# A change to a kernel

A Trainium2 kernel in Tile for eight cores. Each change is traced through the code before it is run; then its result is given, and at the end why.

## The inputs

From the reference program:

~~~python
D_MODEL = 2048
BATCH = 1
SEQ = 256
DEPTH = 1
N_META = 16
D_MIX = D_MODEL
D_SC = D_MIX // 2
D_CF = D_MIX - D_SC
SC_WIDTH = 3
CF_WIDTH = 31
D_IN = 3 * D_SC + 2 * D_CF
D_FF = 5632
FFN_RES_SCALE = 0.5
EPS = 1e-6
kernel_name = "hymba_parallel_shortconv_conformer_macaron"
_drawn_inputs = setup_float32
def setup_float32(seed: int = 0) -> dict:
    key = jax.random.key(0)
    ks = jax.random.split(key, 24)
    f32 = jnp.float32
    nrm = lambda k, shape, scale: (jax.random.normal(k, shape, f32) * scale).astype(f32)
    gain = lambda k, shape: 1.0 + 0.05 * jax.random.normal(k, shape, f32)
    L = DEPTH
    return {
        "x": jax.random.normal(ks[0], (BATCH, SEQ, D_MODEL), f32),
        "meta_tokens": nrm(ks[1], (N_META, D_MODEL), 1.0),
        "ffn1_norm": gain(ks[2], (L, D_MODEL)),
        "ffn1_w_gate": nrm(ks[3], (L, D_MODEL, D_FF), D_MODEL ** -0.5),
        "ffn1_w_up": nrm(ks[4], (L, D_MODEL, D_FF), D_MODEL ** -0.5),
        "ffn1_w_down": nrm(ks[5], (L, D_FF, D_MODEL), D_FF ** -0.5),
        "mix_norm": gain(ks[6], (L, D_MODEL)),
        "w_in": nrm(ks[7], (L, D_MODEL, D_IN), D_MODEL ** -0.5),
        "b_in": nrm(ks[8], (L, D_IN), 0.02),
        "conv_sc_w": nrm(ks[9], (L, SC_WIDTH, D_SC), SC_WIDTH ** -0.5),
        "conv_cf_w": nrm(ks[10], (L, CF_WIDTH, D_CF), CF_WIDTH ** -0.5),
        "conv_cf_b": nrm(ks[11], (L, D_CF), 0.02),
        "ln_cf_g": gain(ks[12], (L, D_CF)),
        "ln_cf_b": nrm(ks[13], (L, D_CF), 0.02),
        "w_out": nrm(ks[14], (L, D_MIX, D_MODEL), D_MIX ** -0.5),
        "ffn2_norm": gain(ks[15], (L, D_MODEL)),
        "ffn2_w_gate": nrm(ks[16], (L, D_MODEL, D_FF), D_MODEL ** -0.5),
        "ffn2_w_up": nrm(ks[17], (L, D_MODEL, D_FF), D_MODEL ** -0.5),
        "ffn2_w_down": nrm(ks[18], (L, D_FF, D_MODEL), D_FF ** -0.5),
        "final_norm": gain(ks[19], (D_MODEL,)),
    }
def setup_float32(seed=0):
    import zlib
    import numpy as np
    out = dict(_drawn_inputs(seed))
    spreads = {}
    factors = {'b_in': 2.828, 'conv_cf_b': 4.561, 'ln_cf_g': 2.959, 'ln_cf_b': 8.0, 'ffn2_norm': 3.503}
    for name, (base, spread) in spreads.items():
        noise = np.random.default_rng([zlib.crc32(name.encode()), seed]).standard_normal(out[name].shape)
        drawn = base * np.exp(spread * noise) if base else spread * noise
        out[name] = __import__('jax').numpy.asarray(drawn.astype(out[name].dtype))
    for name, factor in factors.items():
        out[name] = (out[name] * factor).astype(out[name].dtype)
    return out
def setup_inputs():
    return {k: jnp.asarray(v).astype(jnp.bfloat16) for k, v in setup_float32(0).items()}
~~~

## The kernel

This version passes the check below.

~~~python
from concourse import mybir
import concourse.bass as bass
import concourse.masks as masks
C = ("core_a", "core_b", "hbm")
G = [list(range(8))]
EPS = 1e-6
def input_shard_spec():
    col = (None, None, C)
    return {
        "x": col, "meta_tokens": (None, C), "ffn1_norm": (None, C),
        "ffn1_w_gate": col, "ffn1_w_up": col, "ffn1_w_down": col,
        "ffn2_w_gate": col, "ffn2_w_up": col, "ffn2_w_down": col,
        "w_out": col, "conv_sc_w": col, "conv_cf_w": col,
        "conv_cf_b": (None, C), "ln_cf_g": (None, C), "ln_cf_b": (None, C),
        "mix_norm": (None, C), "ffn2_norm": (None, C), "final_norm": (C,),
    }
def kernel(tc, ins, outs):
    nc = tc.nc
    bf = mybir.dt.bfloat16
    f32 = mybir.dt.float32
    AF = mybir.ActivationFunctionType
    OP = mybir.AluOpType
    ET = mybir.EngineType
    out = outs[0][:].flatten_outer_dims()
    T, TO, NM = 272, 256, 16
    V, A, P, PE, SP = nc.vector, nc.scalar, nc.gpsimd, nc.tensor, nc.sync
    ins = {k: v[:] for k, v in ins.items()}
    x = ins["x"][0]
    meta = ins["meta_tokens"]
    pid_s = nc.sync.partition_id()
    with (
        tc.sbuf_pool(name="sb", bufs=1) as sb,
        tc.sbuf_pool(name="tmp", bufs=2) as tmp,
        tc.psum_pool(name="pacc", bufs=5) as pacc,
        tc.psum_pool(name="ptp", bufs=1) as ptp,
        tc.psum_pool(name="pfin", bufs=2) as pfin,
    ):
        def st(shape, dt, name, tag=None):
            return sb.tile(shape, dt, name=name, tag=tag or name)
        def acc():
            return pacc.tile([128, 512], f32, name="acc")
        def tp(shape=(128, 512), dt=f32):
            return ptp.tile(list(shape), dt, name="tp")
        hA1 = [st([128, 8, T], bf, f"hA1_{j}") for j in range(6)]
        hA2 = [t[:, :, 0:TO] for t in hA1]
        xg1 = [st([128, 8, T], bf, f"xg1_{i}") for i in range(2)]
        xg2 = [t[:, :, 0:TO] for t in xg1]
        fin = [st([128, 8, 130], f32, f"fin_{i}") for i in range(2)]
        yA = [t[:, :, 0:TO // 2].bitcast(bf) for t in fin]
        stA = [st([128, 8, 4], f32, f"st_{i}") for i in range(4)]
        shared = [t[:] for t in hA1 + xg1 + fin + stA]
        with (
            tc.collective(replica_groups=G, shared_outs=shared, sems=27) as cc,
            tc.manual_schedule(engines={ET.PE, ET.SP, ET.DVE, ET.Activation, ET.Pool}),
        ):
            sems = list(cc.sems)
            def gather(dst, src, pattern="R p f -> S p R f"):
                s = sems.pop(0)
                inc = cc.remote_dma_broadcast_einops(dst, src, remote_sem=s, repeat=pattern)
                cc.wait_inc(s, inc, acquire=[dst])
            hist = []
            def dep(d, on):
                tc.add_manual_dep(
                    d.ins, on.ins.name,
                    mybir.DependencyInfo(mybir.DependencyClass.Sync, mybir.DependencyReason.DATA),
                    reason="pace")
            def wl(o, i, us=1.0, after=None):
                d = nc.sync.dma_start(out=o, in_=i)
                if after is not None:
                    dep(d, after)
                ahead = 0.0
                for prev, c in reversed(hist):
                    if ahead >= 2.4:
                        dep(d, prev)
                        break
                    ahead += c
                hist.append((d, us))
            xn = st([128, 2, 256], bf, "xn")
            xm = st([16, 256], bf, "xm")
            vA = st([2, 128], bf, "vA")
            vB = st([45, 128], bf, "vB")
            row = lambda n: ins[n].rearrange("o (k p) -> (o k) p", p=128)
            nc.sync.dma_start(out=xn[:], in_=x.rearrange("(t p) d -> p t d", p=128))
            nc.scalar.dma_start(out=vA[:], in_=row("ffn1_norm"))
            nc.scalar.dma_start(out=xm[:], in_=meta)
            def gu_load(pref, tagA):
                g = ins[pref + "_w_gate"][0].rearrange("(k p) f -> p k f", p=128)
                u = ins[pref + "_w_up"][0].rearrange("(k p) f -> p k f", p=128)
                gA = st([128, 16, 320], bf, pref + "gA", tagA + "g")
                uA = st([128, 16, 320], bf, pref + "uA", tagA + "u")
                gB = st([128, 16, 384], bf, pref + "gB", "gB") if pref == "ffn1" else None
                uB = st([128, 16, 384], bf, pref + "uB", "uB") if pref == "ffn1" else None
                return g, u, gA, uA, gB, uB
            W1 = gu_load("ffn1", "A1")
            def ldA(W, a, b, after=None):
                g, u, gA, uA, _, _ = W
                wl(gA[:, a:b], g[:, a:b, 0:320], 0.98, after)
                wl(uA[:, a:b], u[:, a:b, 0:320], 0.98, after)
            def ldB(W, a, b, after=None):
                g, u, _, _, gB, uB = W
                wl(gB[:, a:b], g[:, a:b, 320:704], 1.2, after)
                wl(uB[:, a:b], u[:, a:b, 320:704], 1.2, after)
            wl(W1[2][:, 0:2], W1[0][:, 0:2, 0:320], 0.5)
            wl(W1[2][:, 2:4], W1[0][:, 2:4, 0:320], 0.5)
            wl(W1[3][:, 0:4], W1[1][:, 0:4, 0:320], 0.98)
            mh = st([128, 4], f32, "mh")
            V.memset(mh[:], -0.5)
            jk = tmp.tile([128, 256], bf, name="jk")
            A.activation(jk[:, 0:4], mh[:], AF.Silu)
            A.dma_start(out=vB[0:2, :], in_=row("mix_norm"))
            A.dma_start(out=vB[2:4, :], in_=row("ffn2_norm"))
            A.dma_start(out=vB[9:40, :], in_=ins["conv_cf_w"][0])
            A.dma_start(out=vB[40:43, :], in_=ins["conv_sc_w"][0])
            A.dma_start(out=vB[43:44, :], in_=ins["ln_cf_g"])
            A.dma_start(out=vB[44:45, :], in_=ins["ln_cf_b"])
            bv = ins["b_in"].rearrange("o (g c) -> (o g) c", g=5)
            nc.sync.dma_start(out=vB[4:9, :], in_=bv[:, bass.ds(pid_s * 128, 128)])
            def down_load(pref):
                wd = ins[pref + "_w_down"][0].rearrange("(R f) c -> R f c", R=8)
                d = [st([128, 4, 256], bf, f"{pref}d0", "d0")]
                d += [st([128, 8, 256], bf, f"{pref}d{j + 1}", f"d{j + 1}") for j in range(5)]
                hv = wd[:, 0:64].rearrange("(k e) f c -> e f k c", e=2)
                wl(d[0][0:64], hv[0], 0.4)
                wl(d[0][64:128], hv[1], 0.4)
                for j in range(5):
                    v = wd[:, 64 + 128 * j:192 + 128 * j].rearrange("R p c -> p R c")
                    wl(d[j + 1][:, 0:4], v[:, 0:4], 0.8)
                    wl(d[j + 1][:, 4:8], v[:, 4:8], 0.8)
                return d
            idb = st([128, 128], bf, "idb")
            masks.make_identity(nc, idb[:])
            idf = st([128, 128], f32, "idf")
            masks.make_identity(nc, idf[:])
            onesf = st([128, 128], f32, "onesf")
            V.memset(onesf[:], 1.0)
            onesc = st([128, 1], bf, "onesc")
            V.memset(onesc[:], 1.0)
            onesb = st([1, 128], bf, "onesb")
            V.memset(onesb[:], 1.0)
            own = [st([128, 3], f32, f"own_{i}") for i in range(3)]
            for o in own:
                V.memset(o[:], 0.0)
            zp = st([128, 32 + T], bf, "zp")
            V.memset(zp[:, 0:32], 0.0)
            def powr(o):
                P.tensor_tensor(o, o, mh[:, 0:o.shape[1]], op=OP.pow)
            wz = st([128, T], bf, "wz")
            V.memset(wz[:], 0.0)
            wu = acc()
            def busy(n):
                for _ in range(n):
                    PE.matmul(wu[:, 0:T], wz[:, 0:128], wz[:], start=True, stop=True)
            busy(8)
            t = tp((128, 2), bf)
            PE.transpose(t[:], vA[:], idb[0:2, 0:2])
            g1c = st([128, 2], f32, "g1c")
            V.tensor_copy(g1c[:], t[:])
            xres = st([128, 2, T], f32, "xres")
            tt = []
            for i in range(2):
                t = pfin.tile([128, T], bf, name="pf")
                for h in range(2):
                    PE.transpose(t[:, 16 + 128 * h:144 + 128 * h], xn[:, h, i * 128:(i + 1) * 128], idb[:])
                PE.transpose(t[:, 0:16], xm[:, i * 128:(i + 1) * 128], idb[0:16, 0:16])
                xs = tmp.tile([128, T], bf, name="xs")
                last = V.tensor_scalar(xs[:], t[:], g1c[:, i:i + 1], None, op0=OP.mult)
                gather(xg1[i][:], xs[:])
                tt.append(t)
            busy(18)
            for h in range(2):
                A.activation(jk[:], xn[:, h, :], AF.Square, scale=2048 ** -0.5, accum_out=own[0][:, h:h + 1])
            A.activation(jk[0:16], xm[:], AF.Square, scale=2048 ** -0.5, accum_out=own[0][0:16, 2:3])
            V.tensor_scalar(own[0][:], own[0][:], EPS / 8, None, op0=OP.add)
            gather(stA[0][:, :, 0:3], own[0][:])
            wm1 = st([128, 16, 128], bf, "wmix1")
            wm2 = st([128, 16, 128], bf, "wmix2")
            def mixcopy(W, wm, a, b):
                V.tensor_copy(wm[:, a:b, 0:64], W[2][:, a:b, 0:64])
                V.tensor_copy(wm[:, a:b, 64:128], W[3][:, a:b, 0:64])
            vc = st([128, 45], f32, "vc")
            xresg = st([128, 2, T], f32, "xresg")
            hg = st([128, 2], f32, "hg")
            hb = st([128, 1], f32, "hb")
            id2 = st([128, 128], f32, "id2")
            dgc = st([128, 34, 128], bf, "dgc")
            def small_vectors():
                for i in range(2):
                    V.tensor_copy(xres[:, i, :], tt[i][:])
                t = tp((128, 45), bf)
                PE.transpose(t[:], vB[:], idb[0:45, 0:45])
                V.tensor_copy(vc[:], t[:])
                for i in range(2):
                    V.tensor_scalar(xresg[:, i, :], xres[:, i, :], vc[:, i:i + 1], None, op0=OP.mult)
                V.tensor_scalar(hg[:], vc[:, 0:2], 0.5, None, op0=OP.mult)
                V.tensor_scalar(hb[:], vc[:, 8:9], 0.5, None, op0=OP.mult)
                V.tensor_scalar(id2[:], idf[:], 2.0, None, op0=OP.mult)
                for k in range(16, 34):
                    A.activation(dgc[:, k, :], idb[:], AF.Copy, scale=vc[:, 9 + k:10 + k])
            wl(W1[2][:, 4:8], W1[0][:, 4:8, 0:320], 0.98)
            wl(W1[3][:, 4:8], W1[1][:, 4:8, 0:320], 0.98, last)
            for q in range(2, 4):
                ldA(W1, 4 * q, 4 * q + 4)
            for q in range(4):
                ldB(W1, 4 * q, 4 * q + 4)
            D1 = down_load("ffn1")
            Wi = st([128, 5, 2, 8, 128], bf, "Wi")
            wiv = ins["w_in"][0].rearrange("(r i p) (g c) -> p g i r c", i=2, p=128, g=5)
            def ldWi(order, after=None):
                for g, i in order:
                    wl(Wi[:, g, i], wiv[:, g, i, :, bass.ds(pid_s * 128, 128)], 1.46, after)
            ldWi(((3, 0), (4, 0), (3, 1)))
            bcf = st([1, 128], bf, "bcf")
            nc.sync.dma_start(out=bcf[:], in_=ins["conv_cf_b"])
            Wo = st([128, 16, 256], bf, "Wo")
            wov = ins["w_out"][0].rearrange("(k p) c -> p k c", p=128)
            W2 = gu_load("ffn2", "A2")
            CH = ((128, 0), (128, 128), (16, 256))
            CH2 = CH[:2]
            def stat_mm(t, src, chunks, m):
                for c in (0, 2, 1) if len(chunks) == 3 else (0, 1):
                    n, c0 = chunks[c]
                    PE.matmul(t[0:n, c:c + 1], src[:, m, c0:c0 + n], onesc[:], start=m == 0 and c == 0,
                              stop=m == 1 and c == 1)
            def stat_send(t, chunks, o, dst):
                si = V.tensor_scalar(o[:, 0:2], t[:, 0:2], EPS / 8, None, op0=OP.add)
                if len(chunks) > 2:
                    si = V.tensor_scalar(o[0:16, 2:3], t[0:16, 2:3], EPS / 8, None, op0=OP.add)
                nch = len(chunks)
                gather(dst[:, :, 0:nch], o[:, 0:nch])
                return si
            def stat_sum(src, chunks, name):
                nch = len(chunks)
                rr = tmp.tile([128, 4], f32, name="rr")
                V.reduce_sum(rr[:, 0:nch], src[:, :, 0:nch].rearrange("p r c -> p c r"), axis=mybir.AxisListType.X)
                powr(rr[:, 0:nch])
                t = tp()
                n_all = sum(n for n, _ in chunks)
                for c, (n, c0) in enumerate(chunks):
                    dg = st([128, 128], f32, f"{name}dg{c}", f"dg{c}")
                    V.tensor_scalar(dg[0:n, 0:n], idf[0:n, 0:n], rr[0:n, c:c + 1], None, op0=OP.mult)
                    PE.matmul(t[:, c0:c0 + n], onesf[0:n, :], dg[0:n, 0:n], start=True, stop=True)
                rb = st([128, n_all], f32, name, "rb")
                V.tensor_copy(rb[:], t[:, 0:n_all])
                return rb
            def silu(o, v):
                A.activation(o, v, AF.Silu)
            def half_out(a, rb, n, hA):
                tg = tmp.tile([128, T], f32, name="tg")
                V.tensor_tensor(tg[0:64, 0:n], a[0:64, 0:n], rb[0:64, 0:n], op=OP.mult)
                tu = tmp.tile([128, T], bf, name="tu")
                V.tensor_tensor(tu[0:64, 0:n], a[64:128, 0:n], rb[64:128, 0:n], op=OP.mult)
                sg = tmp.tile([128, T], bf, name="sg")
                silu(sg[0:64, 0:n], tg[0:64, 0:n])
                hh = tmp.tile([128, T], bf, name="hh")
                V.tensor_tensor(hh[0:64, 0:n], sg[0:64, 0:n], tu[0:64, 0:n], op=OP.mult)
                gather(hA[0][0:64], hh[0:64, 0:n])
            def half_move(hA):
                V.tensor_copy(hA[0][64:128, 0:8:2, :], hA[0][0:64, 1:8:2, :])
            def pair_out(ag, au, rb, n, dst):
                tg = tmp.tile([128, T], f32, name="tg")
                V.tensor_tensor(tg[:, 0:n], ag[:, 0:n], rb[:, 0:n], op=OP.mult)
                tu = tmp.tile([128, T], bf, name="tu")
                V.tensor_tensor(tu[:, 0:n], au[:, 0:n], rb[:, 0:n], op=OP.mult)
                sg = tmp.tile([128, T], bf, name="sg")
                silu(sg[:, 0:n], tg[:, 0:n])
                hh = tmp.tile([128, T], bf, name="hh")
                V.tensor_tensor(hh[:, 0:n], sg[:, 0:n], tu[:, 0:n], op=OP.mult)
                gather(dst[:], hh[:, 0:n])
            def lhsA(W, wm, m, k):
                if m == 0:
                    return wm[:, k, :]
                j, s = divmod(m - 1, 2)
                return W[2 + s][:, k, 64 + 128 * j:192 + 128 * j]
            korder = list(range(0, 16, 2)) + list(range(1, 16, 2))
            def gate_up(W, wm, xg, n, hA, mid, rbf, first):
                accG = [acc() for _ in range(5)]
                def mmG(m, ks):
                    for k in ks:
                        PE.matmul(accG[m][:, 0:n], lhsA(W, wm, m, k), xg[k % 2][:, k // 2, :],
                                  start=k == 0, stop=k == 15)
                if first:
                    plan = ((0, 2), (1, 3), range(4, 8), range(8, 12), range(12, 16))
                    copies = {0: (0, 4), 2: (4, 8), 3: (8, 16)}
                else:
                    plan = ((0, 2), (4, 6), (1, 3), (5, 7), range(8, 12), range(12, 16))
                    copies = {0: (0, 4), 1: (4, 8), 4: (8, 16)}
                for q, ks in enumerate(plan):
                    if q in copies:
                        k0, k1 = copies[q]
                        for k in range(k0, k1, 4):
                            mixcopy(W, wm, k, k + 4)
                    for m in (1, 3, 2, 4, 0) if first and q < len(plan) - 1 else range(5):
                        mmG(m, ks)
                    mid(q)
                    if q == (3 if first else 4):
                        rb = rbf()
                half_out(accG[0], rb, n, hA)
                for j in range(2):
                    pair_out(accG[1 + 2 * j], accG[2 + 2 * j], rb, n, hA[1 + j])
                if first:
                    for k in range(16):
                        V.tensor_scalar(dgc[:, k, :], idb[:], vc[:, 9 + k:10 + k], None, op0=OP.mult)
                groups = ((0, 1), (2,))
                for js in groups:
                    ab = {j: (acc(), acc()) for j in js}
                    step = 4 if len(js) > 1 else 16
                    for k0 in range(0, 16, step):
                        for j in js:
                            for s in range(2):
                                for k in range(k0, k0 + step):
                                    PE.matmul(ab[j][s][:, 0:n], W[4 + s][:, k, 128 * j:128 * j + 128],
                                              xg[k % 2][:, k // 2, :], start=k == 0, stop=k == 15)
                    if js[0] == 2:
                        half_move(hA)
                    for j in js:
                        pair_out(*ab[j], rb, n, hA[3 + j])
            gate_up(W1, wm1, xg1, T, hA1, lambda q: small_vectors() if q == 1 else None,
                    lambda: stat_sum(stA[0], ((128, 16), (128, 144), (16, 0)), "rb1"), True)
            kt = ([(1, r) for r in range(8)] + [(0, q) for q in range(4)] + [(j, r) for j in range(2, 6) for r in range(8)])
            def hop(hA, j, r):
                return hA[0][:, 2 * r, :] if j == 0 else hA[j][:, r, :]
            accD = [acc(), acc()]
            def mmD(m, q):
                j, r = kt[q]
                PE.matmul(accD[m][:, 0:T], D1[j][:, r, 128 * m:128 * m + 128], hop(hA1, j, r),
                          start=q == 0, stop=q == 43)
            for q in range(12):
                mmD(0, q)
                mmD(1, q)
            x1 = st([128, 2, T], f32, "x1")
            x1g = st([128, 2, T], f32, "x1g")
            sq = st([128, 2, T], bf, "sq")
            tst = tp()
            for m in range(2):
                for q in range(12, 44):
                    mmD(m, q)
                    if m == 1 and q == 30:
                        stat_mm(tst, sq, CH, 0)
                xs = tmp.tile([128, T], bf, name="xs")
                xsi = V.scalar_tensor_tensor(xs[:], accD[m][:, 0:T], hg[:, m:m + 1], xresg[:, m, :],
                                       op0=OP.mult, op1=OP.add)
                gather(xg1[m][:], xs[:])
                if m == 0:
                    ldWi(((4, 1),), xsi)
                V.scalar_tensor_tensor(x1[:, m, :], accD[m][:, 0:T], 0.5, xres[:, m, :],
                                       op0=OP.mult, op1=OP.add)
                A.activation(sq[:, m, :], x1[:, m, :], AF.Square, scale=2048 ** -0.5)
                V.tensor_scalar(x1g[:, m, :], x1[:, m, :], vc[:, 2 + m:3 + m], None, op0=OP.mult)
            accW = dict((m, acc()) for m in (3, 4, 1, 2, 0))
            def mmW(m, i, rs=range(8)):
                c0 = (16, 14, 14, 0, 0)[m]
                for r in rs:
                    PE.matmul(accW[m][:, c0:T], Wi[:, m, i, r, :], xg1[i][:, r, c0:T],
                              start=i == 0 and r == 0, stop=i == 1 and r == 7)
            mmW(3, 0)
            stat_mm(tst, sq, CH, 1)
            si = stat_send(tst, CH, own[1], stA[1])
            ldWi(((1, 0), (2, 0), (1, 1), (2, 1), (0, 0), (0, 1)), si)
            wl(Wo[:, 0:4], wov[:, 0:4], 0.8)
            wl(Wo[:, 4:8], wov[:, 4:8], 0.8)
            wl(Wo[:, 8:12], wov[:, 8:12], 0.8)
            mmW(4, 0)
            mmW(4, 1)
            rr = tmp.tile([128, 4], f32, name="rr")
            V.reduce_sum(rr[:, 0:3], stA[1][:, :, 0:3].rearrange("p r c -> p c r"), axis=mybir.AxisListType.X)
            powr(rr[:, 0:3])
            trb = tp()
            rb2 = st([128, T], f32, "rb2", "rb")
            for c in (2, 0, 1):
                n, c0 = CH[c]
                dg = st([128, 128], f32, f"rb2dg{c}", f"dg{c}")
                V.tensor_scalar(dg[0:n, 0:n], idf[0:n, 0:n], rr[0:n, c:c + 1], None, op0=OP.mult)
                PE.matmul(trb[:, c0:c0 + n], onesf[0:n, :], dg[0:n, 0:n], start=True, stop=True)
            mmW(3, 1)
            gv = st([128, T], f32, "gv")
            av = st([128, T], f32, "av", "xresg")
            for z0, z1 in ((0, 144), (144, T)):
                V.tensor_copy(rb2[:, z0:z1], trb[:, z0:z1])
                V.tensor_tensor(gv[:, z0:z1], accW[4][:, z0:z1], rb2[:, z0:z1], op=OP.mult)
                A.activation(gv[:, z0:z1], gv[:, z0:z1], AF.Tanh, bias=hb[:], scale=0.5)
                V.tensor_tensor(av[:, z0:z1], accW[3][:, z0:z1], rb2[:, z0:z1], op=OP.mult)
                V.tensor_scalar(gv[:, z0:z1], gv[:, z0:z1], 0.5, 0.5, op0=OP.mult, op1=OP.add)
                V.scalar_tensor_tensor(zp[:, 32 + z0:32 + z1], av[:, z0:z1], vc[:, 7:8], gv[:, z0:z1],
                                       op0=OP.add, op1=OP.mult)
            mmW(1, 0)
            lnp = st([128, 4], f32, "lnp")
            pzs = [acc(), acc()]
            for c in range(2):
                pz = pzs[c]
                for k in range(31):
                    PE.matmul(pz[:, 0:128], zp[:, 18 + k + 128 * c:146 + k + 128 * c], dgc[:, k, :],
                              start=k == 0, stop=False)
                PE.matmul(pz[:, 0:128], onesb[:], bcf[:], start=False, stop=True)
                A.activation(jk[:, 0:128], pz[:, 0:128], AF.Square, scale=1.0 / 32, accum_out=lnp[:, 2 + c:3 + c])
                lni = A.activation(jk[:, 128:256], pz[:, 0:128], AF.Copy, scale=1.0 / 1024, accum_out=lnp[:, c:c + 1])
            gather(stA[2][:], lnp[:])
            wl(Wo[:, 12:16], wov[:, 12:16], 0.8, lni)
            ldA(W2, 0, 4, lni)
            mmW(1, 1)
            mmW(2, 0)
            mmW(2, 1)
            ls = st([128, 4], f32, "ls")
            V.reduce_sum(ls[:], stA[2][:].rearrange("p r c -> p c r"), axis=mybir.AxisListType.X)
            vr = st([128, 2], f32, "vr")
            V.tensor_tensor(vr[:], ls[:, 0:2], ls[:, 0:2], op=OP.mult)
            V.tensor_tensor(vr[:], ls[:, 2:4], vr[:], op=OP.subtract)
            V.tensor_scalar(vr[:], vr[:], 0.0, EPS, op0=OP.max, op1=OP.add)
            powr(vr[:])
            cv = st([128, T], f32, "cv")
            V.tensor_tensor(cv[:, 14:T], accW[1][:, 14:T], rb2[:, 14:T], op=OP.mult)
            zn = st([128, 2, 128], bf, "zn")
            t = tp((128, TO), bf)
            yc = st([128, TO], bf, "yc")
            nb = st([128, 1], f32, "nb")
            V.tensor_scalar(nb[:], ls[:, 1:2], vr[:, 1:2], -1.0, op0=OP.mult, op1=OP.mult)
            V.tensor_scalar(zn[:, 0, :], pzs[0][:, 0:128], ls[:, 0:1], vr[:, 0:1], op0=OP.subtract, op1=OP.mult)
            A.activation(zn[:, 1, :], pzs[1][:, 0:128], AF.Identity, scale=vr[:, 1:2], bias=nb[:])
            mmW(0, 0)
            for c in range(2):
                PE.transpose(t[:, 128 * c:128 * c + 128], zn[:, c, :], idb[:])
            yci = A.activation(yc[:], t[:], AF.Silu, scale=vc[:, 43:44], bias=vc[:, 44:45])
            gather(yA[1], yc[:])
            vv = st([128, T], f32, "vv")
            V.tensor_tensor(vv[:, 14:T], accW[2][:, 14:T], rb2[:, 14:T], op=OP.mult)
            V.tensor_scalar(vv[:, 14:T], vv[:, 14:T], vc[:, 6:7], None, op0=OP.add)
            cvv = st([128, T], bf, "cvv")
            V.scalar_tensor_tensor(cvv[:, 14:T], cv[:, 14:T], vc[:, 5:6], vv[:, 14:T], op0=OP.add, op1=OP.mult)
            mmW(0, 1)
            ps = acc()
            for k in range(3):
                PE.matmul(ps[:, 0:TO], dgc[:, 31 + k, :], cvv[:, 14 + k:14 + k + TO], start=k == 0, stop=k == 2)
            bvv = st([128, TO], f32, "bvv", "cv")
            V.tensor_tensor(bvv[:], accW[0][:, 16:T], rb2[:, 16:T], op=OP.mult)
            ys = st([128, TO], bf, "ys")
            ysi = V.scalar_tensor_tensor(ys[:], bvv[:], vc[:, 4:5], ps[:, 0:TO], op0=OP.add, op1=OP.mult)
            gather(yA[0], ys[:])
            ldA(W2, 4, 8, ysi)
            wl(W2[2][:, 8:12], W2[0][:, 8:12, 0:320], 0.98)
            wl(W2[3][:, 8:12], W2[1][:, 8:12, 0:320], 0.98)
            accO = [acc(), acc()]
            def mmO(m, i):
                for r in range(8):
                    PE.matmul(accO[m][:, 0:TO], Wo[:, 8 * i + r, 128 * m:128 * m + 128], yA[i][:, r, :],
                              start=i == 1 and r == 0, stop=i == 0 and r == 7)
            mmO(0, 1)
            mmO(1, 1)
            x2 = st([128, 2, TO], f32, "x2", "xres")
            sq2 = st([128, 2, TO], bf, "sq2", "sq")
            tst = tp()
            for m in range(2):
                mmO(m, 0)
                xs = tmp.tile([128, T], bf, name="xs")
                xsi = V.scalar_tensor_tensor(xs[:, 0:TO], accO[m][:, 0:TO], vc[:, 2 + m:3 + m], x1g[:, m, 16:T],
                                       op0=OP.mult, op1=OP.add)
                gather(xg2[m][:], xs[:, 0:TO])
                V.tensor_tensor(x2[:, m, :], accO[m][:, 0:TO], x1[:, m, 16:T], op=OP.add)
                A.activation(sq2[:, m, :], x2[:, m, :], AF.Square, scale=2048 ** -0.5)
            gB2 = st([128, 16, 384], bf, "ffn2gB", "gB")
            uB2 = st([128, 16, 384], bf, "ffn2uB", "uB")
            W2 = W2[:4] + (gB2, uB2)
            ldA(W2, 12, 16, xsi)
            for q in range(4):
                ldB(W2, 4 * q, 4 * q + 4)
            pf = [pfin.tile([128, 512], f32, name="pf") for _ in range(2)]
            def residual(i):
                for h in range(2 - i):
                    PE.matmul(pf[h][:, 128 * i:128 * i + 128], x2[:, i, 128 * h:128 * h + 128], id2[:],
                              start=i == 0, stop=False)
            residual(0)
            def mid2(q):
                if q:
                    return
                stat_mm(tst, sq2, CH2, 0)
                stat_mm(tst, sq2, CH2, 1)
                stat_send(tst, CH2, own[2], stA[3])
                residual(1)
            gate_up(W2, wm2, xg2, TO, hA2, mid2,
                    lambda: stat_sum(stA[3], CH2, "rb3"), False)
            gfb = st([128, 256], bf, "gfb")
            nc.sync.dma_start(out=gfb[:], in_=ins["final_norm"].unsqueeze(0).to_broadcast([128, 256]))
            D2 = down_load("ffn2")
            def down(h, c0, c1, a):
                for q, (j, r) in enumerate(kt):
                    PE.matmul(a, hop(hA2, j, r)[:, 128 * h:128 * h + 128], D2[j][:, r, c0:c1],
                              start=False, stop=q == 43)
            fo = [st([128, 130], f32, f"fo{h}") for h in range(2)]
            jk2 = st([128, 256], bf, "jk2")
            fs = st([128, 3], f32, "fs")
            def down_out(h, c0, c1, a, col, n):
                V.scalar_tensor_tensor(fo[h][:, c0 // 2:c1 // 2].bitcast(bf), a, 0.5, gfb[:, c0:c1],
                                       op0=OP.mult, op1=OP.mult)
                A.activation(jk2[:, c0:c1], a, AF.Square, scale=0.5 * 2048 ** -0.5, accum_out=fs[:, n:n + 1])
                V.tensor_scalar(fo[h][:, col:col + 1], fs[:, n:n + 1], EPS / (8 if h == 0 else 16), None, op0=OP.add)
            down(0, 0, 256, pf[0][:, 0:256])
            down_out(0, 0, 256, pf[0][:, 0:256], 128, 0)
            gather(fin[0][:, :, 0:129], fo[0][:, 0:129])
            down(1, 0, 128, pf[1][:, 0:128])
            down_out(1, 0, 128, pf[1][:, 0:128], 128, 1)
            gather(fin[1][:, :, 0:64], fo[1][:, 0:64])
            pl = acc()[:, 0:128]
            PE.matmul(pl, x2[:, 1, 128:256], id2[:], start=True, stop=False)
            down(1, 128, 256, pl)
            down_out(1, 128, 256, pl, 129, 2)
            gather(fin[1][:, :, 64:130], fo[1][:, 64:130])
            oo = st([128, 2, 2048], bf, "oo", "Wo")
            for h in range(2):
                rs = tmp.tile([128, 1], f32, name="rs")
                V.reduce_sum(rs[:], fin[h][:, :, 128:129 + h], axis=mybir.AxisListType.XY)
                powr(rs[:])
                ov = oo[:, h, :].rearrange("p (r c) -> p r c", r=8)
                src = [fin[h][:, r0:r1, 0:128].bitcast(bf) for r0, r1 in ((0, 3), (3, 6), (6, 8))]
                V.tensor_scalar(ov[:, 0:3], src[0], rs[:], None, op0=OP.mult)
                A.activation(ov[:, 6:8], src[2], AF.Copy, scale=rs[:])
                V.tensor_scalar(ov[:, 3:6], src[1], rs[:], None, op0=OP.mult)
                for e, c0, c1 in ((nc.sync, 0, 768), (nc.scalar, 1536, 2048), (nc.sync, 768, 1536)):
                    e.dma_start(out=out[128 * h:128 * h + 128, c0:c1], in_=oo[:, h, c0:c1])
~~~

## The check

Each version is built for the chip and then run in the instruction-level simulator with its race detector on. The run must end, and the outputs must be finite and agree with the reference within bounds. A version can fail by a data race, a semaphore race, a deadlock, NaN or inf, wrong values, a read of memory that it has not written, or a refusal by the build. The simulator fills memory that was never written with NaN and refuses most reads of bytes that still belong to an earlier tile. Tile gives a tile its slot at its first write; tiles of one tag take their slots in the order in which the code first writes them, while other ready work may be reordered; a deadlock over slots is found when the kernel is built.

## Change 1, to the kernel above

~~~diff
--- before.py
+++ after.py
@@ -214,8 +214,8 @@
             Wo = st([128, 16, 256], bf, "Wo")
             wov = ins["w_out"][0].rearrange("(k p) c -> p k c", p=128)
             W2 = gu_load("ffn2", "A2")
-            CH = ((128, 0), (128, 128), (16, 256))
-            CH2 = CH[:2]
+            CH = ((128, 16), (128, 144), (16, 0))
+            CH2 = ((128, 0), (128, 128))
             def stat_mm(t, src, chunks, m):
                 for c in (0, 2, 1) if len(chunks) == 3 else (0, 1):
                     n, c0 = chunks[c]
@@ -289,11 +289,12 @@
                         k0, k1 = copies[q]
                         for k in range(k0, k1, 4):
                             mixcopy(W, wm, k, k + 4)
-                    for m in (1, 3, 2, 4, 0) if first and q < len(plan) - 1 else range(5):
+                    last = q == len(plan) - 1
+                    for m in (1, 3, 2, 4, 0) if first and not last else range(5):
                         mmG(m, ks)
+                        if last and m == 1:
+                            rb = rbf()
                     mid(q)
-                    if q == (3 if first else 4):
-                        rb = rbf()
                 half_out(accG[0], rb, n, hA)
                 for j in range(2):
                     pair_out(accG[1 + 2 * j], accG[2 + 2 * j], rb, n, hA[1 + j])
@@ -370,12 +371,14 @@
                 n, c0 = CH[c]
                 dg = st([128, 128], f32, f"rb2dg{c}", f"dg{c}")
                 V.tensor_scalar(dg[0:n, 0:n], idf[0:n, 0:n], rr[0:n, c:c + 1], None, op0=OP.mult)
-                PE.matmul(trb[:, c0:c0 + n], onesf[0:n, :], dg[0:n, 0:n], start=True, stop=True)
-            mmW(3, 1)
+                if c == 1:
+                    mmW(3, 1)
+                to = accW[0] if c == 1 else trb
+                PE.matmul(to[:, c0:c0 + n], onesf[0:n, :], dg[0:n, 0:n], start=True, stop=True)
             gv = st([128, T], f32, "gv")
             av = st([128, T], f32, "av", "xresg")
             for z0, z1 in ((0, 144), (144, T)):
-                V.tensor_copy(rb2[:, z0:z1], trb[:, z0:z1])
+                V.tensor_copy(rb2[:, z0:z1], (accW[0] if z0 else trb)[:, z0:z1])
                 V.tensor_tensor(gv[:, z0:z1], accW[4][:, z0:z1], rb2[:, z0:z1], op=OP.mult)
                 A.activation(gv[:, z0:z1], gv[:, z0:z1], AF.Tanh, bias=hb[:], scale=0.5)
                 V.tensor_tensor(av[:, z0:z1], accW[3][:, z0:z1], rb2[:, z0:z1], op=OP.mult)
@@ -436,7 +439,6 @@
             gather(yA[0], ys[:])
             ldA(W2, 4, 8, ysi)
             wl(W2[2][:, 8:12], W2[0][:, 8:12, 0:320], 0.98)
-            wl(W2[3][:, 8:12], W2[1][:, 8:12, 0:320], 0.98)
             accO = [acc(), acc()]
             def mmO(m, i):
                 for r in range(8):
@@ -458,7 +460,8 @@
             gB2 = st([128, 16, 384], bf, "ffn2gB", "gB")
             uB2 = st([128, 16, 384], bf, "ffn2uB", "uB")
             W2 = W2[:4] + (gB2, uB2)
-            ldA(W2, 12, 16, xsi)
+            wl(W2[3][:, 8:12], W2[1][:, 8:12, 0:320], 0.98, xsi)
+            ldA(W2, 12, 16)
             for q in range(4):
                 ldB(W2, 4 * q, 4 * q + 4)
             pf = [pfin.tile([128, 512], f32, name="pf") for _ in range(2)]
~~~

### Trace

1. The diff, hunk by hunk.
 - `CH` becomes (128,16),(128,144),(16,0), and `CH2` becomes the literal (128,0),(128,128). They touch `stat_mm`, `stat_send`, the `rb2` loop and the columns of `own[1]`/`stA[1]`.
 - In `gate_up` a local `last` appears, and `rb = rbf()` moves into the last plan entry after m == 1. It touches tags `tp`, `rb`, `dg0..2`, `rr` and the `accG` banks.
 - In the `rb2` loop, `mmW(3, 1)` moves before the c == 1 matmul, and that matmul writes `accW[0]` instead of `trb`.
 - The `rb2` copy reads `accW[0]` for the second range.
 - The load of `W2[3][:, 8:12]` moves later, carrying `xsi`; `ldA(W2, 12, 16)` loses its `after`.

2. Chunks. Does every reader of `CH` agree on which token sits in which stat column? `stat_mm` writes `t[0:n, c:c+1]` from `src[:, m, c0:c0 + n]`: column 0 holds positions 16..143, column 1 holds 144..271, column 2 holds 0..15 on 16 partitions. `stat_send` copies columns 0:2 on 128 partitions and column 2 on 0:16, so the partition counts match. The `rb2` loop expands c through the same `CH`: c=2 to columns 0:16, c=0 to 16:144, c=1 to 144:272. The largest end, 144+128, is 272 = T. `sq` is written over all T columns by the two `A.activation(sq[:, m, :]...)`. The mapping is consistent.

3. Does the start flag still suit the order (0,2,1)? The only start is m=0, c=0, which writes 128 partitions and so clears the bank on all four quadrants. Columns 2 and 1 then find clear bits and overwrite; at m=1 all three add. The Trainium skill's PSUM page states exactly this for bits cleared per bank and quadrant. Columns are disjoint, so nothing is lost.

4. `CH2` equals the former first two entries (128,0),(128,128). `stat_mm(tst, sq2, CH2, ...)` and `stat_sum(stA[3], CH2, ...)` work on TO = 256 columns, which is right.

5. `last` in `gate_up`. Is the outer `last = V.tensor_scalar(...)`, used by `wl(..., last)`, overwritten? The new assignment is inside a function without nonlocal, so it is local. It is set before both uses in each trip. The outer use also runs earlier.

6. When is `rb` bound? For the first FFN, `plan` has 5 entries: q=0 and q=3 give last False, q=4 gives True. The order is then `range(5)`, so m=0 runs, m=1 runs, `rbf()` runs once, then m=2,3,4. For the second, the 6-entry plan gives q=5. `half_out(accG[0], rb, n, hA)` follows the loop, so `rb` exists.

7. Can the moved `rbf` block the `tp` slot, which has one buffer? In the first FFN, the earlier `tp` tile is that of `small_vectors` at q=1, read out by `V.tensor_copy(vc[:], t[:])`. In the second, `tst` is written and read in `mid2` at q=0 through `stat_send`. Both readers come before `rbf` and need no later PE work. The tiles `rb`, `dg` and `rr` keep their order of first writes.

8. Could PE wait for ever in the middle of the last trip? The ones-matmul needs `dg`, which needs `powr` on Pool, then the reduce of `stA`, then the gather sent at the start (first FFN) or at q=0 (second). The last `mixcopy` is at q=3 or q=4, ahead of the reduce on DVE, and only needs weight loads. No link leads back to m=2..4. The gather order is unchanged because the stat gathers precede `half_out` in both versions, so the same semaphores are popped in the same order.

9. `accW[0]` as a carrier. Does it write what the copy reads? c=2 writes `trb` 0:16, c=0 writes `trb` 16:144, and c=1 writes `accW[0]` 144:272. The copies take (0,144) from `trb` and (144,272) from `(accW[0] if z0 else trb)`. Every byte read has been written; z0 = 0 selects `trb`, z0 = 144 selects `accW[0]`.

10. Slots of `acc`, 5 buffers. First writes now run: accD0, accD1, W3, W4, W0, W1, pz0, pz1, W2, ps, accO. W0 is the fifth. W1 and pz0 need the accD slots, whose readers (`xs`, `x1`) are already ahead on DVE. pz1 needs one slot of W3/W4, with W0, W1 and pz0 still held. W3 and W4 are last read by the `av`/`gv` products of the second range, which depend only on PE work already issued: mmW(4,*), mmW(3,1) and the c=1 matmul. W2 takes the other slot. `ps` is the sixth live demand: W1 ends at `cv`, pz0/pz1 at `zn`, W2 at `vv`, all upstream of `cvv`, which `ps` reads anyway. accO takes slots freed by those. No cycle over slots.

11. Does `mmW(0, 0)` meet stale data or a reader in its bank? Its first matmul has start at i=0, r=0 and covers 16:272, clearing the bank's bits. It must follow the DVE copy of 144:272, a write after read on one tile that Tile orders; that copy is far earlier on DVE and waits for no later PE work. `bvv` reads 16:T, all rewritten.

12. A bank conflict between the c=1 matmul and the first `rb2` copy? `trb` is in `ptp` and `accW[0]` in `pacc`, so they use separate banks. `V.tensor_tensor` takes one PSUM input and `rb2` from SBUF, legal for VectorE. The fp32 matmul writes 128 columns inside one bank.

13. The `mmW(3, 1)` move: `accW[3]` is complete before the `av` product, and i=1, r=7 still stops the group. Its inputs `Wi[:, 3, 1]` and `xg1[1]` are unaffected.

14. Loads. `W2[3]` is uA and `W2[1]` the up weights, also after `W2 = W2[:4] + (gB2, uB2)`. k 8:12 is first read at q=4 or its `mixcopy`, after the DMA in the code, so Tile orders it. `xsi` needs `Wo` and `yA`; every `Wo` load is ahead on SP. `ldA(W2, 12, 16)` comes behind on the same issuing queue. Pacing through `hist` only points backward. No load is lost or doubled.

15. Weighing: the riskiest new access is the early use of `accW[0]` as broadcast scratch. It closes through the matching split at 144, the start in `mmW(0, 0)`, and the W3/W4 releases before pz1. No fault was found, so the forecast is that it passes.

Verdict before the run: it passes the check (chance of passing: 92 in 100).

### Result

The version passed the check.

## Why change 1 passed

A near version read memory that it had not written, or went out of bounds:

~~~text
concourse.bass_interp.WorkerFailure: Worker process crashed during simulation: 1 (exit code 1), 2 (exit code 1), 3 (exit code 1), 4 (exit code 1), 6 (exit code 1), 7 (exit code 1), 8 (exit code 1)
Worker 1 raised RuntimeError: Attempt to read data for psum tensor tp_759 (id: 26) accessed memory that's potentially conflicting with
- tp_396 (line 43, id: 11)
(The other workers' errors are in this exception's `raised`, and on stderr.)
~~~

From that version to this one:

~~~diff
--- before.py
+++ after.py
@@ -215,6 +215,6 @@
             wov = ins["w_out"][0].rearrange("(k p) c -> p k c", p=128)
             W2 = gu_load("ffn2", "A2")
-            CH = ((128, 0), (128, 128), (16, 256))
-            CH2 = CH[:2]
+            CH = ((128, 16), (128, 144), (16, 0))
+            CH2 = ((128, 0), (128, 128))
             def stat_mm(t, src, chunks, m):
                 for c in (0, 2, 1) if len(chunks) == 3 else (0, 1):
~~~

The riskiest place is the `rb2` broadcast, split over two PSUM tiles. The writers take their columns from `CH`; the readers cut at a fixed 144 in `for z0, z1 in ((0, 144), (144, T))`. With `CH = ((128, 16), (128, 144), (16, 0))`, c=2 and c=0 fill `trb` 0:16 and 16:144, and c=1, sent to `accW[0]`, fills 144:272. Each copy reads exactly what was written.

The near version differs only in `CH` and `CH2`. With `((128, 0), (128, 128), (16, 256))`, `trb` receives 0:128 and 256:272, and `accW[0]` receives 128:256. The first copy then reads `trb` 128:144, which nobody wrote. `ptp` has one buffer, so those bytes still belong to an earlier `tp` tile. That fits the message: a read of `tp_759` conflicting with `tp_396`. The message does not name the instruction, but in the near version the first copy is the only read of a `tp` tile that reaches columns its own tile did not write. The second copy would also read `accW[0]` 256:272 unwritten in this group (not run).

The deciding rule is the check's own: most reads of bytes that still belong to an earlier tile are refused. `CH2` had to become a literal, since the second feed-forward has only 256 columns and starts at 0.

On a chip. No chip run of this version is shown, and a pass in the simulator leaves that open.

The trace in hindsight. The forecast was right, and step 9 decided it by matching written columns 0:16, 16:144 and 144:272 to the copies. Step 10 is false in part: it says of W1, pz0/pz1 and W2 that their ends are "all upstream of `cvv`". Only `cv` (W1) and `vv` (W2) feed `cvv`; `zn`, the reader of pz0/pz1, does not. W1's release through `cv` alone gives `ps` its slot, so the conclusion stands. The pass settles, for the build and the simulator, the doubts over acc slots, the moved `rbf`, the stat-column order and the late `W2[3]` load. No step rested on left-out lines.

To carry over. When a broadcast is divided between two PSUM tiles, compute the columns each writer fills from the chunk table and compare them with the fixed split at which the readers switch tiles.
